# A change to a kernel

A Trainium2 kernel in raw Bass. Each change is traced through the code before it is run; then its result is given, and at the end why.

## The inputs

From the reference program:

~~~python
D_MODEL = 1024
BATCH = 1
SEQ = 1024
DEPTH = 2
N_MIXERS = 2
N_LAYERS_A = (DEPTH + 1) // 2
N_LAYERS_B = DEPTH // 2
CHUNK = 64
EPS = 1e-6
GDN_HEADS = 8
GDN_DK = 128
GDN_DV = 128
GDN_CONV = 4
GDN_QK = GDN_HEADS * GDN_DK
GDN_V = GDN_HEADS * GDN_DV
GDN_QKV = 2 * GDN_QK + GDN_V
GDN_IN = 2 * GDN_QK + 2 * GDN_V + 2 * GDN_HEADS
GLA_HEADS = 4
GLA_DK = D_MODEL // 2 // GLA_HEADS
GLA_DV = D_MODEL // GLA_HEADS
GLA_GATE_RANK = 16
GLA_TAU = 16.0
GLA_K = GLA_HEADS * GLA_DK
GLA_V = GLA_HEADS * GLA_DV
GLA_IN = 2 * GLA_K + 2 * GLA_V + GLA_GATE_RANK
D_FF = 2816
FFN_CONV = 3
kernel_name = "hybrid_gdn_gla_convglu_sandwich"
_drawn_inputs = setup_inputs
def setup_inputs(seed: int = 0) -> dict:
    key = jax.random.key(seed)
    ks = jax.random.split(key, 20)
    f32 = jnp.float32
    nrm = lambda k, shape, scale: jax.random.normal(k, shape, f32) * scale
    gain = lambda k, shape: 1.0 + 0.05 * jax.random.normal(k, shape, f32)
    dt = jnp.exp(jax.random.uniform(ks[4], (N_LAYERS_A, GDN_HEADS), f32,
                                    np.log(1e-3), np.log(1e-1)))
    return {
        "x": jax.random.normal(ks[0], (BATCH, SEQ, D_MODEL), f32),
        "gdn_w_in": nrm(ks[1], (N_LAYERS_A, D_MODEL, GDN_IN), D_MODEL ** -0.5),
        "gdn_conv_w": nrm(ks[2], (N_LAYERS_A, GDN_CONV, GDN_QKV), GDN_CONV ** -0.5),
        "gdn_a_log": jnp.log(jax.random.uniform(ks[3], (N_LAYERS_A, GDN_HEADS), f32, 1.0, 16.0)),
        "gdn_dt_bias": dt + jnp.log(-jnp.expm1(-dt)),
        "gdn_o_norm": gain(ks[5], (N_LAYERS_A, GDN_DV)),
        "gdn_w_out": nrm(ks[6], (N_LAYERS_A, GDN_V, D_MODEL), GDN_V ** -0.5),
        "gla_w_in": nrm(ks[7], (N_LAYERS_B, D_MODEL, GLA_IN), D_MODEL ** -0.5),
        "gla_w_gate_up": nrm(ks[8], (N_LAYERS_B, GLA_GATE_RANK, GLA_K), GLA_GATE_RANK ** -0.5),
        "gla_gate_bias": nrm(ks[9], (N_LAYERS_B, GLA_K), 0.1),
        "gla_o_norm": gain(ks[10], (N_LAYERS_B, GLA_DV)),
        "gla_w_out": nrm(ks[11], (N_LAYERS_B, GLA_V, D_MODEL), GLA_V ** -0.5),
        "mix_pre_norm": gain(ks[12], (DEPTH, D_MODEL)),
        "mix_post_norm": gain(ks[13], (DEPTH, D_MODEL)),
        "ffn_pre_norm": gain(ks[14], (DEPTH, D_MODEL)),
        "ffn_post_norm": gain(ks[15], (DEPTH, D_MODEL)),
        "ffn_w_up": nrm(ks[16], (DEPTH, D_MODEL, 2 * D_FF), D_MODEL ** -0.5),
        "ffn_conv_w": nrm(ks[17], (DEPTH, FFN_CONV, 2 * D_FF), FFN_CONV ** -0.5),
        "ffn_w_down": nrm(ks[18], (DEPTH, D_FF, D_MODEL), D_FF ** -0.5),
    }
def setup_inputs(seed=0):
    import zlib
    import numpy as np
    out = dict(_drawn_inputs(seed))
    spreads = {}
    factors = {}
    for name, (base, spread) in spreads.items():
        noise = np.random.default_rng([zlib.crc32(name.encode()), seed]).standard_normal(out[name].shape)
        drawn = base * np.exp(spread * noise) if base else spread * noise
        out[name] = __import__('jax').numpy.asarray(drawn.astype(out[name].dtype))
    for name, factor in factors.items():
        out[name] = (out[name] * factor).astype(out[name].dtype)
    return out
~~~

## The kernel

This version passes the check below. Parts that the changes do not touch are left out, as marked.

~~~python
import math
from contextlib import ExitStack
import concourse.bass as bass
from concourse import mybir
P = 128
T = 1024
D = 1024
KT = D // P
NT = T // P
HALF = 512
EPS = 1e-6
F32 = mybir.dt.float32
# ... lines 13 to 26 left out
def buffers(nc, ctx, home=None):
# ... lines 28 to 32 left out
    def ps(name, shape, dt=F32):
        return ctx.enter_context(nc.psum_tensor(name, shape, dt))
# ... lines 35 to 39 left out
    def sem(name):
        made.append(ctx.enter_context(nc.semaphore(tag + name)))
        return made[-1]
# ... lines 43 to 63 left out
class FirstWeight:
# ... lines 65 to 70 left out
        self.sem = sem
# ... lines 72 to 74 left out
    def high(self, act):
        act.wait_ge(self.s_raw, 16)
        act.activation(self.w_hi[:, :], self.raw[:, :], ACT.Copy).then_inc(self.s_hi, 1)
    def low(self, pool):
# ... lines 79 to 87 left out
class FirstFill:
# ... lines 89 to 99 left out
        self.sem = sem
# ... lines 101 to 107 left out
    def small_high(self, act):
        act.wait_ge(self.s_small, 16)
        act.activation(self.small_hi, self.small_raw[:, :, :], ACT.Copy).then_inc(self.s_small_hi, 1)
    def small_low(self, pool):
        pool.wait_ge(self.s_small_hi, 1)
        pool.tensor_tensor(self.small_lo, self.small_raw[:, :, :], self.small_hi.bitcast(F32),
                           ALU.subtract).then_inc(self.s_small_lo, 1)
    def high(self, act):
        act.wait_ge(self.s_raw, 16)
        act.activation(self.w_hi[:, :], self.raw[:, :], ACT.Copy).then_inc(self.s_hi, 1)
    def low(self, pool):
# ... lines 119 to 140 left out
def feed_forward(nc, stack, layer, consts, w_up, conv_w, w_down, hidden, x_in, x_out, post_gain, pre_gain, x_hi, x_lo,
# ... lines 142 to 146 left out
    sem = ahead.sem
# ... lines 148 to 223 left out
    def owner(half_slot):
        for k in range(FIRST_DOWN + STEPS):
            at, n = place(k)
# ... lines 227 to 232 left out
    def part_of(buffers_, k):
        at, n = place(k)
# ... lines 235 to 251 left out
    def _(sp):
# ... lines 253 to 320 left out
    def _(pool):
        def low(k, source):
# ... lines 323 to 356 left out
    def _(act):
        def copy(k, source):
            if last_owner[k] is not None:
                act.wait_ge(s_prod, last_owner[k] + 1)
            act.activation(part_of(w_hi, k), source, ACT.Copy).then_inc(s_hi, 1)
# ... lines 362 to 372 left out
        def token_sum_high(n, out):
# ... lines 374 to 376 left out
            act.activation(out, temps[TEMP_OF[n]], ACT.Copy).then_inc(s_thi, 1)
        def scaled_gate(p):
# ... lines 379 to 384 left out
            act.activation(gate[:, :], gate_ps[:, :], ACT.Copy, scale=taps[:, p, 2:3]).then_inc(s_scaled, 1)
# ... lines 386 to 397 left out
        def keep_first(pair):
# ... lines 399 to 403 left out
            act.activation(p1, part_ps[0][:, near], ACT.Copy).then_inc(s_p1, 1)
        def high_hidden(d):
# ... lines 406 to 410 left out
            act.activation(h_hi[d % FFN_SLOTS][:, :], h_raw[d % HIDDEN_RAWS][:, :], ACT.Copy).then_inc(s_hhi, 1)
# ... lines 412 to 415 left out
        def keep_half(t):
            act.wait_ge(s_part, 2 * t + 1)
            act.activation(acc[t][:, near], down_ps[t][:, near], ACT.Copy).then_inc(s_eva, 1)
# ... lines 419 to 536 left out
    def _(dve):
# ... lines 538 to 561 left out
        def token_sum_low(n, out, high):
            dve.wait_ge(s_thi, n + 1)
            dve.tensor_tensor(out, temps[TEMP_OF[n]], plain32(high), ALU.subtract).then_inc(s_tlo, 1)
        def first_low(c):
            part = slice(2 * c, 2 * c + 2)
# ... lines 567 to 569 left out
        def second_low(c):
            part = slice(2 * c, 2 * c + 2)
# ... lines 572 to 574 left out
        def fourth_low(c):
            part = slice(2 * c, 2 * c + 2)
            token_sum_low(3 * c + 2, t4_lo[:, part, :], t4_hi[:, part, :])
        def third_low(c):
            part = slice(2 * c, 2 * c + 2)
# ... lines 580 to 596 left out
        def hidden_low(d):
            if d < STEPS:
                dve.wait_ge(s_hhi, d + 1)
                dve.tensor_tensor(h_lo[d % FFN_SLOTS][:, :], h_raw[d % HIDDEN_RAWS][:, :], plain32(h_hi[d % FFN_SLOTS][:, :]),
                                  ALU.subtract).then_inc(s_hlo, 1)
# ... lines 602 to 656 left out
        def x_low(t):
            if pre_gain is None:
                return
            at = slice(t * P, (t + 1) * P)
            for piece, ks in enumerate(last_halved(t, NT)):
                dve.wait_ge(s_xhi, t + 1 + piece)
                dve.tensor_tensor(x_lo[:, ks, at], turned[TURNED_IN[t]][:, ks, :], plain32(x_hi[:, ks, at]),
                                  ALU.subtract).then_inc(s_free, 1)
# ... lines 665 to 728 left out
    def _(pe):
# ... lines 730 to 756 left out
        def quarter_product(p, operand, out, high, low):
            k = task(p, operand)
            pe.wait_ge(s_lo, k + 1)
            for kt in range(KT // 2):
                f = slice(kt * P, (kt + 1) * P)
                last = product3(pe, out, part_of(w_hi, k)[:, f], part_of(w_lo, k)[:, f], high[:, kt, :],
                                low[:, kt, :], kt == 0, kt == KT // 2 - 1)
# ... lines 764 to 783 left out
        def down(d, j, half, first, last):
# ... lines 785 to 791 left out
        def held(j, some):
            for d in some:
                if j == 0:
                    step_ready(d)
                for half in range(2):
                    last = down(d, j, half, False, d == STEPS - 1)
# ... lines 798 to 816 left out
        for d in range(FT):
            step_ready(d)
            for j in range(NT // 2):
# ... lines 820 to 827 left out
                for half in range(2):
                    last = down(d, j, half, d == 0, d == FT - 1)
# ... lines 830 to 832 left out
        for d in range(FT, HELD):
            step_ready(d)
            for j in range(NT // 2):
                for half in range(2):
                    if d == FT:
                        pe.wait_ge((s_eva, s_evd)[half], j + 1)
                    last = down(d, j, half, d == FT, False)
# ... lines 840 to 861 left out
def constants(nc, ctx):
    sb, _ = buffers(nc, ctx)
# ... lines 864 to 894 left out
def first_pass(nc, consts, x_in, pre_gain, x_hi, x_lo, lead):
    ident, eps = consts["ident"], consts["eps"]
    ctx = ExitStack()
    with ctx:
        sb, ps = buffers(nc, ctx)
        sem = semaphores(nc, ctx, "first_")
# ... lines 901 to 915 left out
        def _(sp):
# ... lines 917 to 924 left out
        def _(pool):
# ... lines 926 to 929 left out
            lead.low(pool)
        @block.scalar
        def _(act):
# ... lines 933 to 940 left out
            def high(c):
                act.wait_ge(s_turn, c + 1)
                act.activation(x_hi[:, :, c * P:(c + 1) * P], turned[c % TURNS][:, :, :], ACT.Copy).then_inc(s_hi, 1)
# ... lines 944 to 954 left out
        def _(dve):
# ... lines 956 to 965 left out
            def low(c):
                at = slice(c * P, (c + 1) * P)
                dve.wait_ge(s_hi, c + 1)
                dve.tensor_tensor(x_lo[:, :, at], turned[c % TURNS][:, :, :], x_hi[:, :, at].bitcast(F32),
                                  ALU.subtract).then_inc(s_lo, 1)
            normed(0)
            normed(1)
            for c in range(NT):
                if c + 2 < NT:
                    normed(c + 2)
                low(c)
        @block.tensor
        def _(pe):
# ... lines 979 to 996 left out
B = 16
BLOCK8 = 136
JOINS = (4, 5, 6)
SLOTS = 2
def far_logits(pe, out, x_hi, x_lo, w_both):
    t = slice(HALF, T)
    for kt in range(KT):
        last = product2(pe, out[:, t], w_both[:, kt, :], x_hi[:, kt, t], x_lo[:, kt, t], kt == 0, kt == KT - 1)
# ... lines 1005 to 1013 left out
def mixer_tail(nc, sem, eps, ident, w_out, mixed, x_in, x_out, post_gain, pre_gain, x_hi, x_lo, x_raw, early, w_hi, w_lo, w_raw,
# ... lines 1015 to 1033 left out
    def halves(half):
        return slice(half * HALF, (half + 1) * HALF)
# ... lines 1036 to 1072 left out
    class Scalar:
        @staticmethod
        def weight(act, kt):
            act.wait_ge(s_wraw[kt], 16)
            act.activation(w_hi[kt][:, :], w_raw[kt][:, :], ACT.Copy).then_inc(s_whi, 1)
        @staticmethod
        def mixed_tile(act, t):
            act.wait_ge(s_oraw[t], 16)
            act.activation(x_hi[:, 0:early, tokens(t)], x_raw[:, 0:early, tokens(t)], ACT.Copy) \
                .then_inc(s_ohi, 1)
        @staticmethod
        def keep(act, t, half):
            act.wait_ge(s_part, 2 * t + half + 1)
            act.activation(acc[t][:, halves(half)], part_ps[:, halves(half)], ACT.Copy).then_inc(s_kept, 1)
        @staticmethod
        def last_high(act, source, kt, half):
            act.activation(x_hi[:, kt, halves(half)], source[:, halves(half)], ACT.Copy).then_inc(s_lhi, 1)
        @staticmethod
        def passes(act):
# ... lines 1092 to 1112 left out
            def x_high(n):
                for piece, ks in enumerate(pieces(n)):
                    act.wait_ge(s_turn, n + 1 + piece)
                    act.activation(x_hi[:, ks, tokens(order[n])], turned[n % 2][:, ks, :], ACT.Copy) \
# ... lines 1117 to 1130 left out
    class Pool:
        @staticmethod
        def weight(pool, kt):
            pool.wait_ge(s_whi, kt + 1)
            pool.tensor_tensor(w_lo[kt][:, :], w_raw[kt][:, :], w_hi[kt][:, :].bitcast(F32), ALU.subtract) \
                .then_inc(s_wlo, 1)
        @staticmethod
        def mixed_tile(pool, t):
            pool.wait_ge(s_ohi, t + 1)
            lo, raw, hi = (x[:, 0:early, tokens(t)] for x in (x_lo, x_raw, x_hi))
            pool.tensor_tensor(lo, raw, hi.bitcast(F32), ALU.subtract).then_inc(s_olo, 1)
    class Vector:
        @staticmethod
        def last_low(dve, source, kt, half, count):
            dve.wait_ge(s_lhi, count)
            dve.tensor_tensor(x_lo[:, kt, halves(half)], source[:, halves(half)],
                              x_hi[:, kt, halves(half)].bitcast(F32), ALU.subtract).then_inc(s_llo, 1)
        @staticmethod
        def passes(dve):
# ... lines 1150 to 1169 left out
            def x_low(n):
                x = tokens(order[n])
                for piece, ks in enumerate(pieces(n)):
                    dve.wait_ge(s_xhi, n + 1 + piece)
                    dve.tensor_tensor(x_lo[:, ks, x], turned[n % 2][:, ks, :], x_hi[:, ks, x].bitcast(F32),
                                      ALU.subtract).then_inc(s_free, 1)
# ... lines 1176 to 1253 left out
def gdn(nc, consts, w_in, w_gates, conv_w, a_log, dt_bias, o_gain, x_hi, x_lo, x_raw, mixed, cum_rows, w_out, x_in, x_out,
# ... lines 1255 to 1257 left out
    with ctx:
        home = dict(lead.home)
        sb, ps = buffers(nc, ctx, home)
        sem = lead.sem
# ... lines 1262 to 1282 left out
        cT = chunks("cT")
        m1 = chunks("m1")
        attn = m1
# ... lines 1286 to 1289 left out
        on = chunks("on")
# ... lines 1291 to 1298 left out
        both = sb("g_both", [4 * H, 2 * H])
        logitsT = m1[0:4 * H, :, :].rearrange("p c t -> p (c t)")
# ... lines 1301 to 1303 left out
        factor = sb("g_factor", [P, NT])
        factor_end = sb("g_factorend", [P, NT])
        sso, stdo, rso = (sb(f"g_{x}", [P, NT]) for x in ("sso", "stdo", "rso"))
        masks = consts["masks"]
        scratch = [sb(f"g_{x}", [P, 2 * NT]) for x in ("ss", "std", "rms")]
        near = sb("g_near", [P, NT, 2 * B])
        wide_row = sb("g_widerow", [P, 4 * B * B // 2])
        rowsT = sb("g_rowsT", [P, 4 * B * B // 2])
# ... lines 1312 to 1317 stand in the diff
        near_cT = chunks("nearcT")
        pa = follows.banks
        pm = ps("g_pm", [P, T])
        pt = ps("g_pt", [P, 2 * T])
        logitsT_ps = pt[0:4 * H, 0:T]
        logits_ps = pt[:, T:T + NT * 2 * H].rearrange("p (c n) -> p c n", c=NT)
        b_logits = logits_ps[:, :, 0:H].rearrange("p c h -> p h c")
        a_logits = logits_ps[:, :, H:2 * H].rearrange("p c h -> p h c")
        cum_ps, total_ps = (pt[:, T + HALF + i * H * NT:T + HALF + (i + 1) * H * NT] for i in range(2))
        cumT_ps = pt[0:H * NT, T + 2 * P:T + 3 * P]
        QUARTER = P // 4
        PAIRS = [(slice(2 * b * QUARTER, (2 * b + 1) * QUARTER), slice((2 * b + 1) * QUARTER, (2 * b + 2) * QUARTER),
                  slice(b * QUARTER, (b + 1) * QUARTER)) for b in range(2)]
        kept_rows = slice(0, 3 * QUARTER)
        def by_chunk(x, at=0):
            return x[:, at:at + T].rearrange("p (c t) -> p c t", c=NT)
# ... lines 1334 to 1344 left out
        s_cum, s_cumTp, s_cumT = sem("decay_sums_copied"), sem("decay_rows_in_psum"), sem("decay_rows_copied")
        s_rows, s_col = sem("decay_rows_stored"), sem("decay_by_columns_loaded")
        s_rso = sem("output_factors_made")
        s_dm, s_dx = sem("decay_exponent_made"), sem("decay_exps_made")
        s_ktok, s_ksq, s_kc = sem("keys_by_token_in_psum"), sem("key_squares_made"), sem("keys_copied")
        s_kss, s_kstd, s_fac = sem("key_squares_summed"), sem("key_norms_made"), sem("key_factors_made")
        s_kk, s_at = sem("key_products_done"), sem("coupling_matrix_made")
        s_near, s_back, s_first = sem("near_blocks_copied"), sem("near_inverse_turned"), sem("near_inverse_spread")
# ... lines 1353 to 1358 stand in the diff
        s_kb, s_kn = sem("keys_decayed_from_start"), sem("keys_decayed_to_end")
        s_qd = sem("queries_decayed")
        s_w, s_wn = sem("w_product_done"), sem("w_copied")
        s_vnp, s_vn = sem("new_value_done"), sem("new_value_copied")
        s_kdp, s_state = sem("chunk_output_done"), sem("state_updated")
        s_oc, s_sqo = sem("output_copied"), sem("output_squares_made")
        s_sso, s_stdo = sem("output_squares_summed"), sem("output_deviation")
        s_on, s_oT, s_og, s_ost = sem("output_normed"), sem("output_turned"), sem("output_gated"), sem("output_stored")
        J = len(JOINS)
        L = H - 1
        homes = ((raw[0], w_hi[0]), (w_lo[0], columns), (u[1], first), (firstT, from_start), (u[0], raw[1]),
                 (w_hi[1], w_lo[1]), (cT, aT), (kT, qT))
        out_lo = [placed(nc, f"g_outlo{n}", [P, D], F32R, home[lo.name]) for n, (lo, _) in enumerate(homes)]
        out_raw = [placed(nc, f"g_outraw{n}", [P, D], F32, home[lo.name]) for n, (lo, _) in enumerate(homes)]
        out_hi = [placed(nc, f"g_outhi{n}", [P, D], F32R, home[hi.name]) for n, (_, hi) in enumerate(homes)]
        kept = [vT[:, :], flat(kt), flat(decay), flat(kb)]
        rows = [flat(x) for x in (invT, vb, wTn, m1, inv, on, kn, qdT)]
        tail = mixer_tail(nc, sem, eps, ident, w_out, mixed, x_in, x_out, post_gain, pre_gain, x_hi, x_lo, x_raw, L,
                          out_hi, out_lo, out_raw, kept, rows, scratch, pa, pt[:, 0:T],
                          [pm[:, :].rearrange("p (k t) -> p k t", k=KT),
                           pt[:, T:2 * T].rearrange("p (k t) -> p k t", k=KT)], follows, (4, 0, 1, 5, 2, 3, 6, 7),
# ... lines 1380 to 1400 left out
        def _(sp):
# ... lines 1402 to 1430 left out
            def after(h):
                free = [((s_a, halves(L, 1, 1)),), ((s_dx, 2 * H),), ((s_conv, 3 * L + 2),),
                        ((s_t, 2 * J * L + 2), (s_qd, H)), ((s_conv, 3 * L + 3), (s_a, halves(L, 2, 1)))]
# ... lines 1434 to 1440 left out
                sp.wait_ge(s_m1p, 2 * J * H)
# ... lines 1442 to 1453 left out
        def _(pool):
# ... lines 1455 to 1461 left out
            def split(h, k):
                pool.wait_ge(s_hi, begun(h, k))
                s = slot(k)
                pool.tensor_tensor(w_lo[s][:, :], raw[s][:, :], w_hi[s][:, :].bitcast(F32), ALU.subtract) \
                    .then_inc(s_lo, 1)
            def coupling(h, n):
# ... lines 1468 to 1472 left out
                if n > 1:
                    pool.wait_ge(s_m1p, 2 * J * h + 2 * n)
                elif not peeled(h):
                    pool.wait_ge(s_m1p, 2 * J * h)
                pool.tensor_tensor(cT[:, :, :], aT[:, :, :], each(masks[:, JOINS[n], :]), ALU.mult) \
                    .then_inc(s_ct, 1)
            def near_blocks(h):
                pool.drain()
                pool.wait_ge(s_at, h + 1)
                for q in range(4):
                    at = slice(2 * B * q, 2 * B * (q + 1))
                    if q:
                        pool.drain()
                    ins = pool.tensor_tensor(near[at, :, :], aT[at, :, at], each(ones[at, 0:2 * B]), ALU.mult)
                ins.then_inc(s_near, 1)
# ... lines 1488 to 1495 left out
            def body(h):
                split(h, 1)
                near_blocks(h)
                coupling(h, 0)
                if peeled(h):
                    split(h, 2)
                spread(h, 0)
# ... lines 1503 to 1508 stand in the diff
                coupling(h, 2)
                if not peeled(h):
                    pool.wait_ge(s_kdp, 8 * h)
                pool.wait_ge(s_fac, h + 1)
                pool.tensor_tensor(kn[:, :, :], kt[:, :, :], wide(factor_end[:, :]), ALU.mult).then_inc(s_kn, 1)
                pool.wait_ge(s_kc, h + 1)
                if final(h):
# ... lines 1516 to 1519 left out
            def after(h):
# ... lines 1521 to 1529 left out
                follows.low(pool)
            heads(pool, body, after)
        @block.scalar
        def _(act):
            def high(h, k):
# ... lines 1535 to 1538 left out
                act.activation(w_hi[s][:, :], raw[s][:, :], ACT.Copy).then_inc(s_hi, 1)
            def evict(h, k, half):
                cols = slice(half * HALF, (half + 1) * HALF)
# ... lines 1542 to 1550 left out
                ins = act.activation(out[:, pad + half * HALF:pad + (half + 1) * HALF], pa[:, cols], ACT.Copy)
                if k in (0, 1):
                    row = taps[:, bass.ds(3 * h + 2 * k, 1), :]
                    ins = act.activation((qT, vT)[k][:, cols], pa[:, cols], ACT.Copy, scale=row[:, 0, pad:pad + 1])
                ins.then_inc(s_u, 1)
# ... lines 1556 to 1558 left out
            def decay_exps(h):
# ... lines 1560 to 1564 left out
                act.activation(from_start[:, :, :], by_chunk(columns), ACT.Exp).then_inc(s_dx, 1)
            def key_squares(h):
                act.wait_ge(s_ktok, h + 1)
                if not peeled(h):
                    act.wait_ge(s_ct, J * h)
                act.activation(aT[:, :, :], by_chunk(pm), ACT.Square).then_inc(s_ksq, 1)
                if not peeled(h):
                    act.wait_ge(s_kb, h)
                act.activation(kt[:, :, :], by_chunk(pm), ACT.Copy).then_inc(s_kc, 1)
# ... lines 1574 to 1585 left out
            def scan(h, projects, scans):
# ... lines 1587 to 1592 left out
                for n in range(NT):
                    if scans:
                        act.wait_ge(s_vnp, 8 * (h - 1) + n + 1)
                        act.activation(vn[n % 2][:, :], pt[:, T:T + P], ACT.Copy).then_inc(s_vn, 1)
# ... lines 1597 to 1600 left out
            def output_copy(h):
                act.wait_ge(s_kdp, 8 * h + 8)
                act.activation(on[:, :, :], by_chunk(pt), ACT.Copy).then_inc(s_oc, 1)
# ... lines 1604 to 1608 left out
                act.activation(stdo[:, :], sso[:, :], ACT.Sqrt, scale=1.0 / P, bias=eps[:, 0:1]) \
                    .then_inc(s_stdo, 1)
            def output_norm(h):
                act.wait_ge(s_rso, h + 1)
                for c in range(NT):
                    ins = act.activation(on[:, c, :], on[:, c, :], ACT.Copy, scale=rso[:, c:c + 1])
                ins.then_inc(s_on, 1)
            def m1_copies(h, n):
# ... lines 1617 to 1622 stand in the diff
                        out, psum = m1[:, part, 0:P // 2], by_chunk(pm)[:, part, 0:P // 2]
                    act.activation(out, psum, ACT.Copy).then_inc(s_m1, 1)
            def scale_values(h):
                act.wait_ge(s_vtok, h + 1)
                for c in range(NT):
                    ins = act.activation(vb[:, c, :], by_chunk(pm)[:, c, :], ACT.Copy, scale=stdk[:, c:c + 1])
                ins.then_inc(s_vb, 1)
            def prepare(h):
# ... lines 1631 to 1642 left out
                act.activation(wTn[:, :, :], by_chunk(pm), ACT.Square).then_inc(s_qsq, 1)
# ... lines 1644 to 1673 left out
                act.activation(wTn[:, :, :], by_chunk(pm), ACT.Copy, scale=-1.0).then_inc(s_wn, 1)
# ... lines 1675 to 1725 left out
        def _(dve):
            def conv(x, source, tap_row, landed, some):
                w = taps[:, bass.ds(tap_row, 1), :]
                for n in some:
# ... lines 1730 to 1735 left out
                    else:
                        ins = dve.scalar_tensor_tensor(out=x[:, :], in0=source[:, tap:tap + T],
                                                       scalar=w[:, 0, tap:tap + 1], in1=x[:, :],
                                                       op0=ALU.mult, op1=ALU.add)
                        if n == pad:
                            ins.then_inc(s_conv, 1)
# ... lines 1742 to 1748 left out
            def update_state(h, c):
                added = pt[:, T + HALF:T + HALF + P]
# ... lines 1751 to 1762 left out
            def head_decay(h):
                dve.drain()
                dve.wait_ge(s_col, 16 * h + 16)
                dve.tensor_tensor(decay[:, :, :], by_chunk(columns), wide(hg[:, G_CUM, :]), ALU.subtract)
# ... lines 1767 to 1792 left out
            def coupling_matrix(h):
                dve.drain()
                dve.wait_ge(s_kk, h + 1)
                dve.tensor_tensor(aT[:, :, :], by_chunk(pm), decay[:, :, :], ALU.mult).then_inc(s_at, 1)
# ... lines 1797 to 1841 left out
            def near_back(h):
                dve.drain()
                for i, source in enumerate((square(lane_x).rearrange("p i m -> p m i"), square(lane_x))):
                    held = (wide_row, rowsT)[i][:, :].rearrange("p (m half i) -> p m half i", half=2, i=B)
# ... lines 1846 to 1850 left out
                for i in range(2):
                    dve.transpose(back[i][:, :, :, :].rearrange("p d c (b m) -> p m (c b) d", b=2),
                                  (wide_row, rowsT)[i][:, :].rearrange("p (m e) -> p m e", m=B)).then_inc(s_back, 1)
# ... lines 1854 to 1884 left out
            def output_gate(h):
                dve.wait_ge(s_oT, h + 1)
                dve.scalar_tensor_tensor(out=zc[:, :], in0=pm[:, :], scalar=gain[:, 0:1], in1=zc[:, :],
                                         op0=ALU.mult, op1=ALU.mult).then_inc(s_og, 1)
            def join(h, n):
                for a in range(2):
                    part = slice(a * 4, a * 4 + 4)
                    dve.drain()
                    dve.wait_ge(s_x, 2 * J * h + 2 * n + a + 1)
                    x = pt[:, a * T:(a + 1) * T].rearrange("p (m c t) -> p m c t", m=2, c=4)
                    if n == J - 1:
                        low, high = slice(0, P // 2), slice(P // 2, P)
                        dve.tensor_tensor(invT[low, part, high], invT[low, part, high], x[low, 1, :, high],
                                          ALU.subtract).then_inc(s_t, 1)
                        continue
                    if n:
                        up, down, _ = PAIRS[0]
# ... lines 1902 to 1908 stand in the diff
                                      ALU.subtract)
                    dve.tensor_tensor(invT[:, part, :], firstT[:, part, :], x[:, 1], ALU.subtract).then_inc(s_t, 1)
            def prepare(h):
                if not peeled(h):
                    output_sums(h - 1)
                    output_norm(h - 1)
                join(h, 0)
                dve.wait_ge(s_silu, 3 * h + 2)
                dve.tensor_tensor(qdT[:, :, :], by_chunk(qT), from_start[:, :, :], ALU.mult).then_inc(s_qd, 1)
# ... lines 1918 to 1934 left out
                dve.tensor_tensor(attn[:, :, :], by_chunk(pm), decay[:, :, :], ALU.mult).then_inc(s_ap, 1)
# ... lines 1936 to 1946 left out
            def make_gates():
                dve.wait_ge(lead.s_logits, 1)
                dve.tensor_tensor(both[:, :], ident[0:4 * H, 0:2 * H], ident[0:4 * H, 2 * H:4 * H], ALU.add)
                dve.tensor_copy(logitsT[:, 0:HALF], lead.logits()).then_inc(s_lc, 1)
                lane_sets()
                dve.wait_ge(s_lp, 1)
                dve.tensor_copy(logitsT[:, HALF:T], logitsT_ps[:, HALF:T]).then_inc(s_lc, 1)
# ... lines 1954 to 1975 left out
                dve.tensor_tensor(g_abs[:, :, :], total_ps.rearrange("p (h c) -> p h c", h=H),
                                  gates[:, :, G_CUM, :], ALU.subtract).then_inc(s_gr, 1)
# ... lines 1978 to 1988 left out
            def after(h):
# ... lines 1990 to 1993 left out
                for half in range(2):
                    at = slice(half * HALF, (half + 1) * HALF)
                    dve.scalar_tensor_tensor(out=zc[:, at], in0=pm[:, at], scalar=gain[:, 0:1], in1=zc[:, at],
# ... lines 1997 to 2003 left out
        def _(pe):
            def fill(h, *some):
                for n in some:
                    if final(h) and n >= 24:
                        return
                    k, half, part = n // 8, n // 4 % 2, n % 4
                    s = slot(k)
                    cols = slice(half * HALF, (half + 1) * HALF)
                    if part == 0:
# ... lines 2013 to 2015 left out
                    for kt_ in range(part * KT // 4, (part + 1) * KT // 4):
# ... lines 2017 to 2019 left out
                    if part == 3:
                        last.then_inc(s_a, 1)
            def scan_value(h, c):
                out = pt[:, T:T + P]
# ... lines 2024 to 2031 left out
            def scan_output(h, c):
                out = pt[:, c * P:(c + 1) * P]
# ... lines 2034 to 2039 left out
                if c < NT - 1:
                    last = pe.matmul(pt[:, T + HALF:T + HALF + P], kn[:, c, :], vn[c % 2][:, :],
                                     start=True, stop=True)
                last.then_inc(s_kdp, 1)
            def turn(source):
                for c in range(NT):
                    last = pe.transpose(by_chunk(pm)[:, c, :], source[:, c, :], ident[:, :])
                return last
            def keys_by_token(h):
# ... lines 2049 to 2051 left out
                turn(by_chunk(kT)).then_inc(s_ktok, 1)
            def key_products(h):
                pe.wait_ge(s_kc, h + 1)
                for c in range(NT):
                    at = slice(c * P, (c + 1) * P)
                    last = pe.matmul(pm[:, at], kT[:, at], kT[:, at], start=True, stop=True)
                last.then_inc(s_kk, 1)
            def queries_by_token(h):
                pe.wait_ge(s_silu, 3 * h + 2)
                turn(by_chunk(qT)).then_inc(s_qtok, 1)
# ... lines 2062 to 2064 left out
            def query_key_products(h):
                for c in range(NT):
                    at = slice(c * P, (c + 1) * P)
                    last = pe.matmul(pm[:, at], kT[:, at], qT[:, at], start=True, stop=True)
                last.then_inc(s_g, 1)
            def values_by_token(h):
                pe.wait_ge(s_silu, 3 * h + 3)
                pe.wait_ge(s_ap, h + 1)
                turn(by_chunk(vT)).then_inc(s_vtok, 1)
            low, high = slice(0, P // 2), slice(P // 2, P)
            def coupled(h, n):
                pe.wait_ge(s_ct, J * h + n + 1)
                x = inv if n else first
                for a in range(2):
                    if n:
                        pe.wait_ge(s_t, 2 * J * h + 2 * n - 1 + a)
                    for c in range(4 * a, 4 * a + 4):
                        out = by_chunk(pm)[:, c, :]
# ... lines 2083 to 2089 stand in the diff
            def joined(h, n):
                xT = invT if n else firstT
                for a in range(2):
                    pe.wait_ge(s_m1, 2 * J * h + 2 * n + a + 1)
                    for c in range(4):
                        at = a * T + c * P
                        i = 4 * a + c
                        if n == J - 1:
                            last = pe.matmul(pt[low, at + HALF + P // 2:at + HALF + P], m1[:, i, low],
# ... lines 2099 to 2108 stand in the diff
                                         start=True, stop=True)
                    last.then_inc(s_x, 1)
            def w_product(h):
                pe.wait_ge(s_vb, h + 1)
                pe.wait_ge(s_kb, h + 1)
                pe.wait_ge(s_t, 2 * J * (h + 1))
                for c in range(NT):
                    last = pe.matmul(pm[:, c * P:(c + 1) * P], kb[:, c, :], invT[:, c, :], start=True, stop=True)
# ... lines 2117 to 2217 left out
GLA_HEADS = 4
GLA_DK = 128
GLA_DV = 256
GLA_RANK = 16
GLA_TILES = 6
GLA_TAU = 16.0
def gla(nc, consts, w_in, w_small, w_up, bias, o_gain, x_hi, x_lo, x_raw, mixed, w_out, x_in, x_out, post_gain,
# ... lines 2225 to 2231 left out
    with ctx:
        home = dict(lead.home)
        sb, ps = buffers(nc, ctx, home)
        sem = lead.sem
# ... lines 2236 to 2240 left out
        up = sb("l_up", [2 * GLA_RANK, GLA_HEADS * P])
# ... lines 2242 to 2249 left out
        on = sb("l_on", [P, NT, GLA_DV])
# ... lines 2251 to 2255 left out
        pm = ps("l_pm", [P, T])
        pt = ps("l_pt", [P, 2 * T])
        lowT_ps = pm[0:2 * GLA_RANK, :]
        scratch = [sb(f"l_{x}", [P, 2 * NT]) for x in ("ss", "std", "rms")]
        def by_chunk(x):
            return x[:, :].rearrange("p (c t) -> p c t", c=NT)
# ... lines 2262 to 2285 left out
        out_lo = [placed(nc, f"l_outlo{n}", [P, D], F32R, home[lo.name]) for n, (lo, _) in enumerate(homes)]
        out_raw = [placed(nc, f"l_outraw{n}", [P, D], F32, home[lo.name]) for n, (lo, _) in enumerate(homes)]
        out_hi = [placed(nc, f"l_outhi{n}", [P, D], F32R, home[hi.name]) for n, (_, hi) in enumerate(homes)]
# ... lines 2289 to 2291 left out
        tail = mixer_tail(nc, sem, eps, ident, w_out, mixed, x_in, x_out, post_gain, pre_gain, x_hi, x_lo, x_raw, early,
                          out_hi, out_lo, out_raw, [r[0][:, :], r[1][:, :]], rows, scratch, pa, pm,
                          [pt[:, j * T:(j + 1) * T].rearrange("p (k t) -> p k t", k=KT) for j in range(2)], follows, tuple(range(NT)),
# ... lines 2295 to 2309 left out
        def _(sp):
# ... lines 2311 to 2319 left out
            sp.dma_start(up[0:GLA_RANK, :], w_up).then_inc(s_up_in[0], 16)
            sp.dma_start(up[GLA_RANK:2 * GLA_RANK, :], w_up).then_inc(s_up_in[1], 16)
# ... lines 2322 to 2353 left out
        def _(pool):
            def split(h, k):
                pool.wait_ge(s_hi, GLA_TILES * h + k + 1)
                s = k % SLOTS
                pool.tensor_tensor(w_lo[s][:, :], raw[s][:, :], w_hi[s][:, :].bitcast(F32), ALU.subtract) \
# ... lines 2359 to 2362 left out
            def after(h):
# ... lines 2364 to 2373 left out
                follows.low(pool)
# ... lines 2375 to 2377 left out
        def _(act):
            def high(h, k):
# ... lines 2380 to 2382 left out
                act.activation(w_hi[k % SLOTS][:, :], raw[k % SLOTS][:, :], ACT.Copy).then_inc(s_hi, 1)
            def evict(h, n):
                act.wait_ge(s_a, HALVES * h + n + 1)
                cols = slice(n % 2 * HALF, (n % 2 + 1) * HALF)
                out = (qT, kT, *vT, *r)[n // 2]
                act.activation(out[:, cols], pa[:, cols], ACT.Copy,
# ... lines 2389 to 2403 left out
            def output_squares(h):
                act.wait_ge(s_o, 8 * h + 8)
                act.activation(on[:, :, :], pt[:, :].rearrange("p (c d) -> p c d", c=NT), ACT.Square) \
# ... lines 2407 to 2417 left out
            def end_exps(h):
# ... lines 2419 to 2421 left out
                act.activation(cd[:, :].unsqueeze(2), by_chunk(bh)[:, :, P - 1:P], ACT.Exp)
                act.drain().then_inc(s_endx, 1)
            def prepare(h):
# ... lines 2425 to 2427 left out
                for m in range(N + 1):
# ... lines 2429 to 2432 left out
                    if m == N:
                        act.wait_ge(s_vp, h + 1)
                        act.activation(v[:, :, :], pt[:, :].rearrange("p (c d) -> p c d", c=NT), ACT.Copy) \
# ... lines 2436 to 2441 left out
                act.activation(kt[:, :, :], by_chunk(pm), ACT.Copy).then_inc(s_kt, 1)
# ... lines 2443 to 2479 left out
        def _(dve):
            def update_state(h, c):
                dve.drain()
                dve.wait_ge(s_kdp, 7 * h + c + 1)
                out, psum = state[(c + 1) % 2], pm[:, c % 2 * HALF:c % 2 * HALF + GLA_DV]
# ... lines 2485 to 2490 left out
            def gate_biased(h, half):
                cols = slice(half * HALF, (half + 1) * HALF)
# ... lines 2493 to 2499 left out
            def gate_summed(h):
                dve.wait_ge(s_ln, h + 1)
                dve.scalar_tensor_tensor(out=y[:, :], in0=y[:, :], scalar=0.0, in1=absolute[:, :], op0=ALU.min,
                                         op1=ALU.subtract)
# ... lines 2504 to 2509 left out
            def level_exponent(h, n):
# ... lines 2511 to 2515 left out
                dve.tensor_tensor(ex[n % 2][:, :].rearrange("p (b t) -> p b t", t=2 * s), blocks, middle,
                                  ALU.subtract).then_inc(s_sub, 1)
# ... lines 2518 to 2524 left out
            def level_add(h, m):
                out, mask = (attn, ident[:, :]) if m == 0 else (tmp, masks[:, N - m, :])
                dve.drain()
                for a in range(2):
                    dve.wait_ge(s_lp, M * h + 2 * m + a + 1)
                    dve.tensor_tensor(by_chunk(out)[:, 4 * a:4 * a + 4, :], by_chunk(pm)[:, 4 * a:4 * a + 4, :],
                                      each(mask, 4), ALU.mult).then_inc(s_lacc, 1)
                if m:
                    dve.drain()
                    ins = dve.tensor_tensor(attn[:, :], attn[:, :], tmp[:, :], ALU.add)
                    if m == N:
                        ins.then_inc(s_attn, 1)
# ... lines 2537 to 2539 left out
            def output_norm(h):
# ... lines 2541 to 2543 left out
                dve.tensor_tensor(on[:, :, :], pt[:, :].rearrange("p (c d) -> p c d", c=NT),
                                  wide(rso[:, :], GLA_DV), ALU.mult).then_inc(s_on, 1)
            def output_gate(h):
# ... lines 2547 to 2550 left out
                for j in range(2):
                    dve.scalar_tensor_tensor(out=og[j][:, :], in0=pt[:, j * T:(j + 1) * T], scalar=gain[:, j:j + 1],
# ... lines 2553 to 2558 left out
            def project(h):
                scans = not peeled(h)
                dve.tensor_copy(up_head[:, :], up[:, bass.ds(h * P, P)]).then_inc(s_up, 1)
# ... lines 2562 to 2575 left out
            def prepare(h):
                b = by_chunk(bh)
                dve.tensor_tensor(by_chunk(kd), b[:, :, P - 1:P].to_broadcast([P, NT, P]), b, ALU.subtract) \
# ... lines 2579 to 2598 left out
            dve.tensor_copy(lowT[:, 0:HALF], lead.logits()).then_inc(s_lowT, 1)
# ... lines 2600 to 2603 left out
            dve.tensor_copy(lowT[:, HALF:T], lowT_ps[:, HALF:T]).then_inc(s_lowT, 1)
# ... lines 2605 to 2610 left out
            def after(h):
# ... lines 2612 to 2617 left out
                for half in range(2):
                    at = slice(half * HALF, (half + 1) * HALF)
                    for j in range(2):
                        dve.scalar_tensor_tensor(out=og[j][:, at], in0=pt[:, j * T + half * HALF:j * T + half * HALF + HALF],
                                                 scalar=gain[:, j:j + 1], in1=rc[j][:, at],
# ... lines 2623 to 2630 left out
        def _(pe):
            def project_half(h, n, some=range(KT)):
                k = n // 2
                s = k % SLOTS
                cols = slice(n % 2 * HALF, (n % 2 + 1) * HALF)
# ... lines 2636 to 2647 left out
            def gate_half(h, half):
                cols = slice(half * HALF, (half + 1) * HALF)
# ... lines 2650 to 2652 left out
            def scan_chunk(h, c):
# ... lines 2654 to 2657 left out
                if c < NT - 1:
                    if c >= 2:
                        pe.wait_ge(s_state, 7 * h + c - 1)
                    pe.matmul(pm[:, c % 2 * HALF:c % 2 * HALF + GLA_DV], kt[:, c, :], v[:, c, :],
                              start=True, stop=True).then_inc(s_kdp, 1)
                out = pt[:, c * GLA_DV:(c + 1) * GLA_DV]
                if c:
                    pe.wait_ge(s_state, 7 * h + c)
                    pe.matmul(out, by_chunk(qd)[:, c, :], state[c % 2][:, :], start=True, stop=False)
                pe.matmul(out, by_chunk(attn)[:, c, :], v[:, c, :], start=c == 0, stop=True).then_inc(s_o, 1)
# ... lines 2668 to 2671 left out
            def output_turn(h):
                pe.wait_ge(s_on, h + 1)
                for j in range(2):
                    last = turn(pt[:, j * T:(j + 1) * T].rearrange("p (c t) -> p c t", c=NT),
                                on[:, :, j * P:(j + 1) * P])
                last.then_inc(s_oT, 1)
            def level_product(h, m):
# ... lines 2679 to 2686 left out
                for half in range(2):
                    if m:
                        pe.wait_ge(s_lacc, M * h + 2 * m + half - 1)
                    for c in range(4 * half, 4 * half + 4):
                        last = pe.matmul(by_chunk(pm)[:, c, :], by_chunk(a)[:, c, :], by_chunk(b)[:, c, :],
# ... lines 2692 to 2720 left out
            def prepare(h):
# ... lines 2722 to 2736 left out
                turn(by_chunk(pm), by_chunk(kd)).then_inc(s_ktp, 1)
# ... lines 2738 to 2751 left out
def build_program(nc, x, gdn_w_in, gdn_w_gates, gdn_conv_w, gdn_a_log, gdn_dt_bias, gdn_o_gain, gdn_w_out,
# ... lines 2753 to 2757 left out
    with ExitStack() as ctx:
        consts = constants(nc, ctx)
        home = {}
        sb, _ = buffers(nc, ctx, home)
# ... lines 2762 to 2766 left out
        def first_weight(stack, layer):
            return FirstWeight(nc, semaphores(nc, stack, f"f{layer}_"), layer, ffn_w_up, x_hi, x_lo, banks,
# ... lines 2769 to 2775 left out
        room, _ = buffers(nc, lead_stack, home)
# ... lines 2777 to 2850 left out
~~~

## The check

Each version is built for the chip and then run in the instruction-level simulator with its race detector on. The run must end, and the outputs must be finite and agree with the reference within bounds. A version can fail by a data race, a semaphore race, a deadlock, NaN or inf, wrong values, a read of memory that it has not written, or a refusal by the build. The simulator fills memory that was never written with NaN and refuses most reads of bytes that still belong to an earlier tile.

## Change 1, to the kernel above

~~~diff
--- before.py
+++ after.py
@@ -1312,6 +1312,7 @@
         lane_a = sb("g_lanea", [P, 2 * BLOCK8])
         lane_x = sb("g_lanex", [P, 2 * BLOCK8])
         lane_y = sb("g_laney", [P, B * B // 4])
+        m1_low = rowsT[:, :].rearrange("p (c t) -> p c t", c=NT)
         back = [sb(f"g_back{i}", [P, 2, NT, 2 * B]) for i in range(2)]
         in_half = sb("g_inhalf", [P, 2])
         in_quarter = sb("g_inquarter", [P, 4])
@@ -1353,6 +1354,7 @@
         s_qtok, s_qsq = sem("queries_by_token_in_psum"), sem("query_squares_made")
         s_qss, s_qstd = sem("query_squares_summed"), sem("query_norms_made")
         s_ct, s_m1p, s_m1 = sem("coupling_made"), sem("coupling_product_done"), sem("coupling_product_copied")
+        s_zero = sem("coupling_rows_zeroed")
         s_x, s_t = sem("join_products_done"), sem("blocks_joined")
         s_g, s_ap = sem("query_key_products_done"), sem("query_key_products_decayed")
         s_vtok, s_vb = sem("values_by_token_in_psum"), sem("values_scaled")
@@ -1503,6 +1505,7 @@
                 if not peeled(h):
                     split(h, 2)
                 spread(h, 1)
+                pool.memset(m1_low, 0.0).then_inc(s_zero, 1)
                 coupling(h, 1)
                 if not final(h):
                     split(h, 3)
@@ -1617,6 +1620,14 @@
                 for a in range(2):
                     part = slice(4 * a, 4 * a + 4)
                     act.wait_ge(s_m1p, 2 * J * h + 2 * n + a + 1)
+                    if 0 < n < J - 1:
+                        if a == 0:
+                            act.wait_ge(s_zero, h + 1)
+                        for _, down, packed in PAIRS:
+                            last = act.activation(m1_low[down, part, packed],
+                                                  by_chunk(pm)[0:QUARTER, part, packed], ACT.Copy)
+                        last.then_inc(s_m1, 1)
+                        continue
                     if n < J - 1:
                         out, psum = m1[:, part, :], by_chunk(pm)[:, part, :]
                     else:
@@ -1902,7 +1913,7 @@
                         dve.tensor_tensor(inv[down, part, up], inv[down, part, up], x[down, 0, :, up], ALU.subtract)
                         for up, down, packed in PAIRS:
                             last = dve.tensor_tensor(invT[up, part, down], invT[up, part, down],
-                                                     x[up, 1, :, down], ALU.subtract)
+                                                     x[packed, 1, :, packed], ALU.subtract)
                         last.then_inc(s_t, 1)
                         continue
                     dve.tensor_tensor(inv[kept_rows, part, :], first[kept_rows, part, :], x[kept_rows, 0],
@@ -2083,7 +2094,9 @@
                         if n == J - 1:
                             last = pe.matmul(out[:, low], cT[low, c, :], x[low, c, low], start=True, stop=True)
                         elif n:
-                            last = pe.matmul(out, cT[kept_rows, c, :], x[kept_rows, c, :], start=True, stop=True)
+                            for up, down, packed in PAIRS:
+                                last = pe.matmul(out[0:QUARTER, packed], cT[kept_rows, c, down],
+                                                 x[kept_rows, c, up], start=True, stop=True)
                         else:
                             last = pe.matmul(out, near_cT[:, c, :], x[:, c, :], start=True, stop=True)
                     last.then_inc(s_m1p, 1)
@@ -2099,10 +2112,11 @@
                                              xT[:, i, high], start=True, stop=True)
                             continue
                         if n:
-                            pe.matmul(pt[low, at:at + QUARTER], xT[:, i, low], m1[:, i, 0:QUARTER],
+                            pe.matmul(pt[low, at:at + QUARTER], xT[:, i, low], m1_low[:, i, 0:QUARTER],
                                       start=True, stop=True)
-                            last = pe.matmul(pt[kept_rows, at + HALF:at + HALF + P], m1[:, i, kept_rows], xT[:, i, :],
-                                             start=True, stop=True)
+                            out = pt[low, at + HALF:at + HALF + P // 2].rearrange("p (b t) -> p b t", b=2)
+                            lower = xT[:, i, :].rearrange("p (b half t) -> p b half t", b=2, half=2)[:, :, 1, :]
+                            last = pe.matmul(out, m1_low[:, i, :], lower, start=True, stop=True)
                             continue
                         pe.matmul(pt[kept_rows, at:at + P], xT[:, i, kept_rows], m1[:, i, :], start=True, stop=True)
                         last = pe.matmul(pt[:, at + HALF:at + HALF + P], m1[:, i, :], xT[:, i, :],
~~~

### Trace

1. The hunks in order.
 - `m1_low` is a view of `rowsT`, 512 columns read as 8 × 64. It allocates nothing.
 - `s_zero` is one new semaphore.
 - Pool gains `memset(m1_low, 0.0)` between `spread(h, 1)` and `coupling(h, 1)`.
 - ACT at n = 1 copies two 32×32 blocks per chunk from `pm[0:32]` to `m1_low[down, part, packed]`.
 - DVE at n = 1 reads `x[packed, 1, :, packed]` in place of `x[up, 1, :, down]`.
 - PE `coupled` at n = 1 issues two matmuls per chunk with M = 32, N = 32.
 - PE `joined` at n = 1 reads `m1_low`; its second product is 64 × (2×32).

2. Shapes. `rowsT` has 4·16·16/2 = 512 columns, and 512 = 8·64. QUARTER = 32. `PAIRS` holds b = 0: up 0:32, down 32:64, packed 0:32; and b = 1: up 64:96, down 96:128, packed 32:64. J = 3, so `0 < n < J - 1` means n = 1 only. `near_back` uses `rowsT` as full-width DVE transpose data with the default type of `sb`, as `wide_row` does. The definition of `sb` itself is left out.

3. Is the product in `coupled` still the needed one? The old form was m1[i, j] = sum over k in 0:96 of cT[k, i]·inv[k, j]. With mask 5, C joins 32-blocks into 64-blocks, so m1 has rows in down b only, reached through k in up b. Times a block-diagonal inverse, it fills columns up b. The new matmul takes `cT[kept_rows, c, down]` and `x[kept_rows, c, up]`, exactly that block, and puts it at `out[0:QUARTER, packed]`. Both up ranges lie in 0:96. The other contracted rows meet the mask's zeros, and inv there was written by `inv[kept_rows, part, :]` at n = 0, as the old product also needed.

4. Do the two starting matmuls damage one another? They write columns 0:32 and 32:64 of one 128-column chunk, partitions 0:32. `start=True` clears bits and not data, as the Trainium skill's PSUM page states, and nothing accumulates afterwards. The first block's data survives the second's clear. The output starts at partition 0 and the contraction at partition 0 with 96 rows, so the tile positions match the operands.

5. The copy. `act.wait_ge(s_m1p, 2 * J * h + 2 * n + a + 1)` for h = 0, n = 1 gives 3 and 4. PE increments after the last chunk of each a; chunks 0–3 fill pm bank 0 and chunks 4–7 fill bank 1. ACT reads bank 0 while PE writes bank 1, so no bank is shared. Input and output are both [32, 4, 32]. Source partitions 0:32 go to 32:64 and 96:128, both starting on quadrants. Everything ACT reads in pm was just written. One `s_m1` increment per a follows the second copy, so the count stays at 2 per n and `joined` waits for 3 and 4. The `continue` skips the old increment, so there is no double count.

6. Who fills the rest of `m1_low`? PE reads all 128 partitions and ACT writes only 64, half of the columns each. The memset supplies zeros elsewhere. `act.wait_ge(s_zero, h + 1)` at a = 0 orders memset before both groups' copies, since a = 1 follows in ACT's queue. PE's wait on `s_m1` then carries the zeroing too. Head 0 waits for 1, a middle head 3 for 4, the last for 8; Pool increments once per `body(h)`.

7. Can memset hit `rowsT` while DVE still transposes from it? `near_back` increments `s_back` after each of the two transposes, and `back[1]` comes from `rowsT`. The waits of `spread` (1488–1495) are left out. Spreading both turned halves needs both transposes, and memset stands after both spreads. Pool's wait there orders it; the printed lines do not show the exact count.

8. Reuse by the next head. DVE writes `rowsT` again in `near_back(h + 1)`. Before that DVE passes `join(h, 1)`, which waits `s_x` for 6h+3 and 6h+4, and those increments follow PE's reads of `m1_low`. For head 0: 3 and 4. Memset of head h+1 comes after `s_back` of that head, hence after the same point. The full DVE call order is left out, but the next near inverse depends on `near_blocks(h + 1)`, behind Pool's whole `body(h)`.

9. Is there a cycle? ACT at n = 1 needs `s_zero`; Pool memset needs only what `spread(h, 1)` already needed. PE's `coupled(h, 1)` needs `s_ct` from `coupling(h, 1)`, which stands after memset on Pool anyway. No new edge points backward.

10. First product in `joined`: `xT[:, i, low]` by `m1_low[:, i, 0:QUARTER]`. Old m1 columns 0:32 were nonzero in rows 32:64 only. In `m1_low`, columns 0:32 hold the b = 0 block at rows 32:64 and zeros elsewhere. Equal. DVE's use of `x[down, 0, :, up]` with pair 0 stays valid.

11. Second product. `lower` splits 128 columns as b, half, t and takes half 1: columns 32:64 and 96:128, shape [128, 2, 32]. `out` is pt partitions 0:64, 64 columns, shape [64, 2, 32]. Row block b is m1's up b, column block b' is down b'. DVE takes `x[packed, 1, :, packed]`, diagonal block (b, b), giving m1ᵀ·invT at [up b, down b]. For b = 1: pt partitions 32:64, columns 32:64, subtracted from `invT[64:96, part, 96:128]`. The transposition is right, and the partitions read lie in the written 0:64.

12. Is that b = 1 subtraction legal? In0 is SBUF starting at 64, in1 is PSUM starting at 32, and output starts at 64. The Trainium skill's VectorE page limits differing start partitions to pairs of SBUF inputs; here only one input is SBUF. One tensor input is PSUM, which is allowed.

13. Does m1, no longer written at n = 1, leave n = 2 stale? At n = 2 PE writes `out[:, low]` and ACT writes `m1[:, part, 0:P // 2]`; `joined` reads `m1[:, i, low]`, exactly those columns. That write over n = 0's content follows `s_m1p` of `coupled(h, 2)`, behind `joined(h, 0)` on PE, whose matmuls complete in order. `coupling(h, 2)` rewrites cT after `s_m1p` reaches 6h+4, past both matmuls of every chunk.

14. Weighing. Algebra, counts and bank use agree. The riskiest new access is Pool's memset over `rowsT`. Its guard toward PE and ACT is `act.wait_ge(s_zero, h + 1)`, and toward DVE the `s_back` wait in the omitted `spread`. The remaining doubt lies in that omitted line and in the total semaphore count. The forecast is a pass.

Verdict before the run: it passes the check (chance of passing: 88 in 100).

### Result

The version passed the check. It also gave the right result on a Trainium2 chip.

## Why change 1 passed

A near version failed with a data race:

~~~text
RaceCondition: Serialization hazard (Pool instruction with Q7 core 4 writing SBUF partitions 64-79 then Pool instruction with Q7 core 0 writing SBUF partitions 64-79): the earlier instruction is Pool instruction #56 and engine Pool is only synchronized with Pool instructions through #52 when the current instruction issues; two Q7 cores both reading, or both writing, the same 16 SBUF partitions at the same time can corrupt data and hang the Pool engine (seen on trn2 hardware). Make the Pool engine wait for the earlier instruction's completion before it issues the current one.
Earlier instruction:
[cut]
~~~

From that version to this one:

~~~diff
--- before.py
+++ after.py
@@ -1506,7 +1506,5 @@
                     split(h, 2)
                 spread(h, 1)
-                for up, _, _ in PAIRS:
-                    ins = pool.memset(m1_low[up, :, :], 0.0)
-                ins.then_inc(s_zero, 1)
+                pool.memset(m1_low, 0.0).then_inc(s_zero, 1)
                 coupling(h, 1)
                 if not final(h):
@@ -1624,4 +1622,6 @@
                     act.wait_ge(s_m1p, 2 * J * h + 2 * n + a + 1)
                     if 0 < n < J - 1:
+                        if a == 0:
+                            act.wait_ge(s_zero, h + 1)
                         for _, down, packed in PAIRS:
                             last = act.activation(m1_low[down, part, packed],
@@ -2105,6 +2105,4 @@
                 for a in range(2):
                     pe.wait_ge(s_m1, 2 * J * h + 2 * n + a + 1)
-                    if n == 1:
-                        pe.wait_ge(s_zero, h + 1)
                     for c in range(4):
                         at = a * T + c * P
~~~

The easiest place to break is the zero fill of `m1_low`, which sits among other Pool instructions and overlaps the blocks ACT writes.

`pool.memset(m1_low, 0.0).then_inc(s_zero, 1)` covers all 128 partitions from partition 0. Each Q7 core then clears the 16 partitions it also serves in other full-width Pool instructions, such as `coupling(h, 1)`. The near version cleared only `m1_low[up, :, :]`, at 0:32 and 64:96. Cores are counted from an operand's start, so in the second memset core 0 writes 64-79. The message names core 4 writing 64-79 before it, in Pool instruction #56. That fits a full-width instruction starting at 0, and it cannot be the 0:32 memset. It is likely one in `spread(h, 1)`, whose lines are left out. Pool was synchronized only through #52, with no wait between.

Clearing everything also zeroes the `down` rows that ACT fills. `act.wait_ge(s_zero, h + 1)` before the copies keeps the zeros from landing on, or racing with, the product. PE's `s_m1` wait then covers both writers, so its own `s_zero` wait could go.

The trace in hindsight. The forecast was right. Step 6 decided it: the memset supplies the unwritten blocks, and ACT's wait puts it before both copies. Steps 3, 10 and 11 close the new algebra. The gap is Pool against Pool: no step counted Q7 cores from the memset's start partition, which is what separates this version from the near one. Step 7 rested on the left-out `spread`, and step 8 partly on the left-out DVE order. The simulator pass settles both for the checker, and the correct chip result agrees. The doubt about the total semaphore count is settled too, since the version was built and ran.

To carry over. When a Pool fill is added or narrowed to a partition slice, count the Q7 cores from its start partition and compare them with neighbouring Pool instructions on the same partitions. When a full fill overlaps another engine's blocks, check that this engine waits for the fill before writing.
